# A change to a kernel

A Trainium2 kernel in Tile for eight cores. Each change is traced through the code before it is run; then its result is given, and at the end why.

## The inputs

From the reference program:

~~~python
D_MODEL = 1024
BATCH = 1
SEQ = 1024
DEPTH = 1
D_MIX = D_MODEL
DIFF_WIDTH = D_MIX // 2
DIFF_HEADS = 4
DIFF_QK_DIM = 64
DIFF_V_DIM = DIFF_WIDTH // DIFF_HEADS
NSA_WIDTH = D_MIX - DIFF_WIDTH
NSA_HEADS = 8
NSA_HEAD_DIM = NSA_WIDTH // NSA_HEADS
NSA_KV_HEADS = 2
NSA_GROUP = NSA_HEADS // NSA_KV_HEADS
CMP_BLOCK = 32
CMP_STRIDE = 16
CMP_HIDDEN = 256
SEL_BLOCK = 64
SEL_TOPK = 8
N_LOCAL_BLOCKS = 2
FORCE_BONUS = 1000.0
WINDOW = 512
Q_BLOCK = 128
SEL_Q_BLOCK = 32
RMS_EPS = 1e-6
NEG_BIG = -1e30
COL_DIFF_Q = DIFF_HEADS * 2 * DIFF_QK_DIM
COL_DIFF_K = DIFF_HEADS * 2 * DIFF_QK_DIM
COL_DIFF_V = DIFF_WIDTH
COL_DIFF_Z = DIFF_WIDTH
COL_NSA_Q = NSA_WIDTH
COL_NSA_KV = 6 * NSA_KV_HEADS * NSA_HEAD_DIM
COL_NSA_Z = NSA_WIDTH
COL_NSA_GATE = 3 * NSA_HEADS
IN_COLS = COL_DIFF_Q + COL_DIFF_K + COL_DIFF_V + COL_DIFF_Z + COL_NSA_Q + COL_NSA_KV + COL_NSA_Z + COL_NSA_GATE
kernel_name = 'hymba_diffattn_nsa_block'
_drawn_inputs = setup_float32
def setup_float32(seed: int = 0) -> dict:
    key = jax.random.key(0)
    ks = jax.random.split(key, 20)
    f32 = jnp.float32
    nrm = lambda k, shape, s: jax.random.normal(k, shape, f32) * s
    return {
        'x': nrm(ks[0], (BATCH, SEQ, D_MODEL), 1.0),
        'norm_g': 1.0 + nrm(ks[1], (DEPTH, D_MODEL), 0.02),
        'w_in': nrm(ks[2], (DEPTH, D_MODEL, IN_COLS), D_MODEL ** -0.5),
        'diff_q_norm_g': 1.0 + nrm(ks[3], (DEPTH, DIFF_QK_DIM), 0.02),
        'diff_k_norm_g': 1.0 + nrm(ks[4], (DEPTH, DIFF_QK_DIM), 0.02),
        'diff_lambda_q1': nrm(ks[5], (DEPTH, DIFF_QK_DIM), 0.1),
        'diff_lambda_k1': nrm(ks[6], (DEPTH, DIFF_QK_DIM), 0.1),
        'diff_lambda_q2': nrm(ks[7], (DEPTH, DIFF_QK_DIM), 0.1),
        'diff_lambda_k2': nrm(ks[8], (DEPTH, DIFF_QK_DIM), 0.1),
        'diff_subln_g': 1.0 + nrm(ks[9], (DEPTH, DIFF_V_DIM), 0.02),
        'nsa_q_norm_g': 1.0 + nrm(ks[10], (DEPTH, NSA_HEAD_DIM), 0.02),
        'nsa_k_norm_g': 1.0 + nrm(ks[11], (DEPTH, 3, NSA_HEAD_DIM), 0.02),
        'cmp_pos': nrm(ks[12], (DEPTH, 2, CMP_BLOCK, NSA_HEAD_DIM), 0.1),
        'cmp_w1': nrm(ks[13], (DEPTH, 2, CMP_BLOCK * NSA_HEAD_DIM, CMP_HIDDEN), (CMP_BLOCK * NSA_HEAD_DIM) ** -0.5),
        'cmp_b1': nrm(ks[14], (DEPTH, 2, CMP_HIDDEN), 0.01),
        'cmp_w2': nrm(ks[15], (DEPTH, 2, CMP_HIDDEN, NSA_HEAD_DIM), CMP_HIDDEN ** -0.5),
        'w_out': nrm(ks[16], (DEPTH, D_MIX, D_MODEL), D_MIX ** -0.5),
    }
def setup_float32(seed=0):
    import zlib
    import numpy as np
    out = dict(_drawn_inputs(seed))
    spreads = {}
    factors = {'norm_g': 3.926,
     'diff_q_norm_g': 7.458,
     'diff_k_norm_g': 8.0,
     'diff_lambda_q1': 200.0,
     'diff_lambda_q2': 2.972,
     'diff_lambda_k2': 4.558,
     'diff_subln_g': 23.568,
     'nsa_q_norm_g': 8.0,
     'nsa_k_norm_g': 8.0,
     'cmp_pos': 5.695,
     'cmp_b1': 36.641}
    for name, (base, spread) in spreads.items():
        noise = np.random.default_rng([zlib.crc32(name.encode()), seed]).standard_normal(out[name].shape)
        drawn = base * np.exp(spread * noise) if base else spread * noise
        out[name] = __import__('jax').numpy.asarray(drawn.astype(out[name].dtype))
    for name, factor in factors.items():
        out[name] = (out[name] * factor).astype(out[name].dtype)
    return out
def setup_inputs():
    return {k: jnp.asarray(v).astype(jnp.bfloat16) for k, v in setup_float32(0).items()}
~~~

## The kernel

This version passes the check below. Parts that the changes do not touch are left out, as marked.

~~~python
import collections
import functools
import itertools
from contextlib import ExitStack
import numpy as np
import concourse.bass as bass
import concourse.tile as tile
from concourse import mybir
from concourse.kernels.custom_comms.operand import DstId, remote_transfer
from concourse.libnrt import PhysicalAddress, logical_to_physical_core_id
from concourse.replica_groups import get_dma_mask_from_physical
F16, BF16, F32 = mybir.dt.float16, mybir.dt.bfloat16, mybir.dt.float32
ACT = mybir.ActivationFunctionType
OP = mybir.AluOpType
AX = mybir.AxisListType
EPS = 1e-6
BIG = 32768.0
KA = 128
C_DQ, C_DK, C_DV, C_KSW, C_KCV, C_VSW, C_NQ, C_NZ, C_NG, C_DZ, C_END = (
    0, 256, 512, 768, 896, 1024, 1152, 1408, 1664, 1688, 1944)
T_ID, T_BIG, T_BD, T_C4, T_W4, T_CMP, T_END = 0, 128, 256, 384, 512, 640, 1144
M_W, M_C, M_D, M_END = 0, 128, 640, 1152
NEG = -1e30
def input_shard_spec():
    return {}
def _rows(b0, b1):
    while b0 < b1:
        n = min(b1 - b0, {0: 4, 1: 1, 2: 2, 3: 1}[b0 % 4])
        yield b0, b0 + n
        b0 += n
def _peer(arm, r):
    phys = logical_to_physical_core_id(arm.logical - arm.logical % 8 + r, arm.node_id_4)
    return PhysicalAddress.from_phys(phys, node_id=arm.node_id_4)
def _tables():
# ... lines 35 to 45 left out
    for j in range(4):
# ... lines 47 to 50 left out
        s16[j, :, T_C4:T_C4 + 128] = np.tile(neg(posn[:, None] <= qpos[None, :]), (1, 4))
        s16[j, :, T_W4:T_W4 + 128] = np.tile(neg(posn[:, None] > qpos[None, :]), (1, 4))
        late = np.where(posn[None, :] <= qpos[:, None], 0.0, NEG)
        msk[j, :, M_W:M_W + 128] = np.tile(np.where(posn[None, :] > qpos[:, None], 0.0, NEG), (4, 1))
        msk[j, :, M_C + 384:M_C + 512] = np.tile(late, (4, 1))
# ... lines 56 to 61 left out
        f32[j, :, 0:32] = np.tile(np.eye(32), (4, 1))
        cs, ss = 16 * np.arange(63)[:, None], 64 * np.arange(16)[None, :]
        f32[j, :63, 32:48] = (cs < ss + 64) & (cs + 32 > ss)
        for T in range(2):
            tt = (128 * (4 * T + np.arange(4))[:, None] + qpos[None, :]).reshape(128)
# ... lines 67 to 72 left out
        f32[j, :, 112] = np.tile(qpos >= 31, 4)
# ... lines 74 to 83 left out
def kernel(tc, ins, outs):
# ... lines 85 to 94 left out
    MM = nc.tensor.matmul
    nc.scalar.preload_act_table_set("natural_log_exp_and_others")
    groups = [list(range(8))]
    with tc.sbuf_pool(name="cst", bufs=1) as cst, tc.sbuf_pool(name="wk", bufs=2) as wk, \
            ExitStack() as stk:
        ps = None
        def T(shape, dt, name):
            return cst.tile(shape, dt, name=name)
        def one_ps(dt=F32, name="one"):
            return ps.tile([128, 512 if dt == F32 else 1024], dt, name=name, tag="one")
        def sm_ps(dt=F32, name="sm"):
            return ps.tile([128, 512 if dt == F32 else 1024], dt, name=name, tag="one")
        def acc_ps(name="acc"):
            return ps.tile([128, 512], F32, name=name, tag="acc", bufs=3)
# ... lines 109 to 112 left out
        wt = cst.tile([128, 8, C_END], BF16, name="wt", tag="w")
        c16 = T([128, T_END], F16, "c16")
        c32 = T([128, 120], F32, "c32")
        cm16 = T([128, M_END], BF16, "cm16")
        pr = T([16, 128], BF16, "pr")
        pr2 = T([9, 128], BF16, "pr2")
        ac(pr[8:16, :], ins["norm_g"][0].rearrange("(t p) -> t p", p=128))
        posv = ins["cmp_pos"][0].rearrange("v (s r) d -> s r v d", r=4)
        ac(pr[0:8, :].rearrange("s (v d) -> s v d", v=2).unsqueeze(1), posv[:, bass.ds(jj, 1), :, :])
        for Th in range(2):
            sp(xb[:, Th:Th + 1, :], xr[:, bass.ds(jj, 1), Th, :])
        sp(c16[:, 0:T_C4], t16[:, 0, 0:T_C4])
        for k, ap in ((0, ins["diff_q_norm_g"][0:1]), (1, ins["diff_k_norm_g"][0:1]),
                      (2, ins["nsa_q_norm_g"][0:1]), (4, ins["nsa_k_norm_g"][0, 0:1])):
            ld(pr2[k:k + 1, :].rearrange("o (v d) -> o v d", v=2), ap.unsqueeze(1).to_broadcast([1, 2, 64]))
        ld(pr2[3:4, :].rearrange("o (v d) -> o v d", v=2), ins["nsa_k_norm_g"][0:1, 1:3])
        ld(pr2[5:9, :], ins["cmp_b1"][0].rearrange("v (h p) -> (v h) p", p=128))
        def wload(dst, n, off):
            sp(wt[:, :, dst:dst + n], w_in[:, :, bass.ds(off, n)])
# ... lines 132 to 138 left out
        for kv in range(2):
            sp(w1[64 * kv:64 * kv + 64].unsqueeze(1), w1v[kv][:, bass.ds(jj, 1), :, :])
        wload(C_VSW, 64, 2944 + g64)
        wload(C_VSW + 64, 64, 3200 + g64)
# ... lines 143 to 155 left out
        def loads_1():
            wload(C_NQ, 256, 2048 + gg * 256)
        def loads_2(q):
            wload(C_DQ, 256, gg * 256)
            q(wt[:, :, C_NZ:C_NZ + 256], w_in[:, :, bass.ds(3328 + gg * 256, 256)])
            q(wt[:, :, C_NG:C_NG + 24], w_in[:, :, 3840:3864])
            q(w2[:], ins["cmp_w2"][0].rearrange("v (h p) d -> p v h d", p=128))
        def loads_3(q):
            q(c16[:, T_C4:].unsqueeze(1), t16[:, bass.ds(jj, 1), T_C4:])
            q(cm16[:].unsqueeze(1), tmk[:, bass.ds(jj, 1), :])
            q(fl(qW[64:96]).unsqueeze(1), tqn[:, bass.ds(gg, 1), :])
            q(kWf[64:96, :], tkn[:, :])
            q(wt[:, :, C_DZ:C_DZ + 256], w_in[:, :, bass.ds(1536 + gg * 256, 256)])
            q(c32[:].unsqueeze(1), t32[:, bass.ds(jj, 1), :])
            for c in range(4):
                q(kDf[64:96, c, :], tkn[:, :])
            q(qD[64:96].rearrange("p h b i -> p (h b i)").unsqueeze(1), tqd[:, bass.ds(gg, 1), :])
            q(fl(qS[64:96]).unsqueeze(1), tqn[:, bass.ds(gg, 1), :])
            q(kSf[64:96, :], tkn[:, :])
            q(sgb[:], ins["diff_subln_g"][0:1, :].to_broadcast([128, 128]))
            for k, n in enumerate(("diff_lambda_q1", "diff_lambda_k1", "diff_lambda_q2", "diff_lambda_k2")):
                q(lamv[:, k, :], ins[n][0:1, :].to_broadcast([128, 64]))
        zeros = T([128, 384], F16, "zeros")
        nc.vector.memset(zeros[:], 0.0)
# ... lines 180 to 183 left out
        mCmp = c16[:, T_CMP:T_CMP + 504]
        ident, bigI, bd64 = c16[:, T_ID:T_ID + 128], c16[:, T_BIG:T_BIG + 128], c16[:, T_BD:T_BD + 128]
        hs = T([128, 4, 64], F16, "hs")
        nc.gpsimd.memset(hs[:, :, 63:64], 0.0)
# ... lines 188 to 199 left out
        EN = mybir.EngineType
        STT = nc.vector.scalar_tensor_tensor
        TT = nc.vector.tensor_tensor
# ... lines 203 to 223 left out
        def xsq(b, dve=False):
            sq = wk.tile([128, 1024], F16, name="sq")
            if dve:
                nc.vector.tensor_tensor_reduce(sq[:], xb[:, b, :], xb[:, b, :], 1.0, 0.0, OP.mult, OP.add, ssq[:, b:b + 1])
            else:
                nc.scalar.activation(sq[:], xb[:, b, :], ACT.Square, accum_out=ssq[:, b:b + 1])
        def xrx(b):
            nc.scalar.activation(rx[:, b:b + 1], ssq[:, b:b + 1], ACT.Ln, bias=epsb[:, 1:2], scale=1.0 / 1024)
            nc.scalar.activation(rx[:, b:b + 1], rx[:, b:b + 1], ACT.Exp, scale=-0.5)
        def xtp(b):
            xrx(b)
            dg = wk.tile([128, 128], F16, name="dg")
            nc.scalar.activation(dg[:], ident, ACT.Copy, scale=rx[:, b:b + 1])
            tps[b] = [one_ps(name="tp") for _ in range(2)]
            for dt in range(8):
                MM(tps[b][dt // 4][:, dt % 4 * 128:dt % 4 * 128 + 128], xb[:, b, dt * 128:dt * 128 + 128], dg[:],
                   start=True, stop=True)
        def xev(b, k):
            TT(xT[:, 4 * k:4 * k + 4, b, :], tps[b][k][:].rearrange("p (t q) -> p t q", t=4),
               gvf[:, 8 + 4 * k:12 + 4 * k].unsqueeze(2).to_broadcast([128, 4, 128]), OP.mult)
        own = lambda dt: xT[:, dt].rearrange("p b q -> p (b q)")
        def proj(c0, n, rhs, pt=None, k0=0):
            pt = pt or (acc_ps() if c0 != C_KCV else one_ps())
            for k in range(k0, n // 256):
                for dt in range(8):
                    MM(pt[:, 256 * k:256 * k + 256], wt[:, dt, c0 + 128 * k:c0 + 128 * k + 128], rhs(dt), start=dt == 0, stop=dt == 7)
            return pt[:, :n]
        def vproj(c0, n):
            pt = one_ps()
            for t in range(2):
                for dt in range(8):
                    MM(pt[:, n * t:n * t + n], xT[:, dt, t, :], wt[:, dt, c0:c0 + n], start=dt == 0, stop=dt == 7)
            return pt[:, :2 * n]
        def square(pt, n):
            q2 = wk.tile([128, 512], BF16, name="q2")
            nc.scalar.activation(q2[:, :n], pt, ACT.Square)
            return q2
        def rstd(q2, n):
            s_ = one_ps(name="sp")
            MM(s_[:, :n], bd64, q2[:, :n], start=True, stop=True)
            rs = wk.tile([128, 512], F32, name="rs")
            nc.scalar.activation(rs[:, :n], s_[:, :n], ACT.Ln, bias=epsb[:, 0:1])
            nc.scalar.activation(rs[:, :n], rs[:, :n], ACT.Exp, scale=-0.5)
            return rs
        def sigmoid(e, eng=nc.vector):
            eng.tensor_scalar(e, e, 1e18, 1.0, OP.min, OP.add)
            nc.scalar.activation(e, e, ACT.Ln)
            nc.scalar.activation(e, e, ACT.Exp, scale=-1.0)
        def group_gather(land, mine, vland=None, vmine=None):
            sem = next(sems)
# ... lines 274 to 304 left out
            def wait():
                for arm in tc.SwitchCoreId([EN.Pool], n=256):
                    if arm.logical % 8 == 0:
                        total = sum(bin(get_dma_mask_from_physical(_peer(arm, k).phys, _peer(arm, 0).phys)).count("1")
                                    for k in range(8))
                        cc.wait_inc(sem, total, acquire=[land[:]])
# ... lines 311 to 313 left out
        def warm_up(n, warm=warm):
            for _ in range(n):
                MM(warm[:, 0:384], zeros[:, 0:128], zeros[:, 0:384], start=True, stop=True)
        warm_up(12)
        prp = one_ps(name="prp")
        MM(prp[:, 0:16], pr[:, :], ident[0:16, 0:16], start=True, stop=True)
        warm_up(5)
        xsq(1, True)
# ... lines 322 to 333 left out
        for k, dst in enumerate((kvA, kvB)):
            TT(dst[:].rearrange("p (m s) -> p m s", s=4), pt.rearrange("p (m s) -> p m s", s=4),
               gvf[:, 4 * k:4 * k + 4].unsqueeze(1).to_broadcast([128, 64, 4]), OP.add)
        pk = proj(C_KSW, 256, own)
        q2k = square(pk, 256)
        hp_ = [one_ps(name="hps%d" % kv) for kv in range(2)]
        for ht in range(2):
            for s in range(8):
                src = kvA if s < 4 else kvB
                for kv in range(2):
                    sl = slice(64 * kv, 64 * kv + 64)
                    MM(hp_[kv][:, 64 * ht:64 * ht + 63], w1[sl, s, 128 * ht:128 * ht + 128],
                       src[sl, :].rearrange("p (m s) -> p s m", s=4)[:, s % 4, s // 4:s // 4 + 63],
                       start=s == 0, stop=s == 7)
        for kv in range(2):
            nc.vector.tensor_copy(hs[:, 2 * kv:2 * kv + 2, 0:63],
                                  hp_[kv][:, 0:128].rearrange("p (k m) -> p k m", k=2)[:, :, 0:63])
        nc.vector.memset(wt[0:1, 0, C_NQ:C_NQ + 2], 0.0)
        group_gather(land1, hs[:].rearrange("p k m -> p (k m)"))
        loads_1()
        pv = vproj(C_VSW, 128)
        prp = one_ps(name="prp")
        MM(prp[:, 0:9], pr2[:, :], ident[0:9, 0:9], start=True, stop=True)
        nc.vector.tensor_copy(gv2[:, 0:9], prp[:, 0:9])
        nc.vector.tensor_scalar(gk[:], gv2[:, 1:5], 8.0, None, OP.mult)
        e2k = T([128, 256], F16, "e2k")
        rsk = rstd(q2k, 256)
        STT(e2k[:], pk, gk[:, 2:3], rsk[:, :256], OP.mult, OP.mult)
        nc.vector.memset(wt[0:1, 0, C_DQ:C_DQ + 2], 0.0)
        nc.scalar.copy(e2v[:, :, :, 0:64], pv.rearrange("p (t h d) -> p t h d", t=2, h=2))
        group_gather(land2, e2k[:], vSW, e2v)
        loads_2(sp)
        pdk = proj(C_DK, 512, own)
        q2d = square(pdk, 512)
        pdv = vproj(C_DV, 256)
        e3k = T([128, 512], F16, "e3k")
        rsd = rstd(q2d, 512)
        STT(e3k[:], pdk, gk[:, 0:1], rsd[:], OP.mult, OP.mult)
        nc.vector.memset(c16[0:1, T_C4:T_C4 + 2], 0.0)
        nc.scalar.copy(e3v[:, :, :, 0:128], pdv.rearrange("p (t h d) -> p t h d", t=2, h=2))
        group_gather(land3, e3k[:], vD, e3v)
        loads_3(sp)
        pnq = proj(C_NQ, 512, own)
        q2n = square(pnq, 512)
        hq = one_ps(name="hq")
        for j in range(4):
            MM(hq[:, 0:256], ident, land1[:, j, :], start=j == 0, stop=j == 3)
        u = T([128, 2, 256], F32, "u")
        TT(u[:, 0, :].rearrange("p (k m) -> p k m", k=4), hq[:, 0:256].rearrange("p (k m) -> p k m", k=4),
           gv2[:, 5:9].unsqueeze(2).to_broadcast([128, 4, 64]), OP.add)
        nc.scalar.activation(u[:, 1, :], u[:, 0, :], ACT.Exp, scale=-1.0)
        pdq_ = acc_ps()
        proj(C_DQ, 256, own, pdq_)
        l2 = lambda sl: land2[sl].rearrange("p j (b i) -> p b j i", b=8)
        sigmoid(u[:, 1, :])
        rsn = rstd(q2n, 512)
        pdq = proj(C_DQ, 512, own, pdq_, 1)
        hT = T([128, 2, 2, 64], F16, "hT")
        TT(hT[:].rearrange("p a b m -> p (a b m)"), u[:, 0, :], u[:, 1, :], OP.mult)
        nc.vector.tensor_copy(kW[0:64], l2(slice(64, 128)))
        for h in range(4):
            sl, c0 = slice(64 * (h % 2), 64 * (h % 2) + 64), 256 * (h // 2)
            v = lambda a: a.rearrange("p (b i) -> p b i", i=32)
            STT(qS[0:64, :, h, :], v(pnq[sl, c0:c0 + 256]), gv2[sl, 2:3], v(rsn[sl, c0:c0 + 256]), OP.mult, OP.mult)
        q2q = square(pdq, 512)
        nc.vector.tensor_copy(qW[0:64], qS[0:64])
        later = collections.deque()
        zD = T([128, 2, 256], F32, "zD")
        zN = T([128, 2, 256], F32, "zN")
        gz = T([128, 2, 256], F16, "gz")
        seen = T([128, 2], F16, "seen")
        zn16 = T([128, 2, 256], F16, "zn16")
        gN = T([128, 2, 3, 4], F32, "gN")
        zst = {}
        def zproj(key, c0, n, t):
            pt = one_ps(name="zps")
            for dt in range(8):
                MM(pt[:, :n], xT[:, dt, t, :], wt[:, dt, c0:c0 + n], start=dt == 0, stop=dt == 7)
            th = wk.tile([128, 280], F32, name="th", bufs=4)
            zc = wk.tile([128, 256], F32, name="zc", bufs=4)
            nc.scalar.activation(th[:, :n], pt[:, :n], ACT.Exp, scale=-1.0)
            nc.scalar.copy(zc[:], pt[:, 0:256])
            zst[key] = zc, th
        def clamp(key):
            e = zst[key][1][:, :280 if key[0] == "n" else 256]
            nc.vector.tensor_scalar(e, e, 1e18, 1.0, OP.min, OP.add)
        def zsig(key):
            e = zst[key][1][:, :280 if key[0] == "n" else 256]
            nc.scalar.activation(e, e, ACT.Ln)
            nc.scalar.activation(e, e, ACT.Exp, scale=-1.0)
        def zfin_n(Th):
            zc, th = zst["n", Th]
            nc.gpsimd.tensor_tensor(zN[:, Th, :], th[:, 0:256], zc[:], OP.mult)
            nc.gpsimd.tensor_copy(gN[:, Th].unsqueeze(2),
                                  th[:, 256:280].rearrange("p (c g h) -> p c g h", c=3, g=2)[:, :, bass.ds(gg, 1), :])
        def zfin_d(Th):
            zc, th = zst["d", Th]
            zd = zD[:, Th, :].rearrange("p (h d) -> p h d", h=2)
            nc.gpsimd.tensor_tensor(zD[:, Th, :], th[:, 0:256], zc[:], OP.mult)
            nc.gpsimd.tensor_tensor(zd, zd, sgf[:].unsqueeze(1).to_broadcast([128, 2, 128]), OP.mult)
        def row_max(dst, lq, kf, tiles):
            for k, (o, e, m) in enumerate(tiles):
                n = 128 * (e - o)
                S = one_ps(name="S")
                MM(S[:, 0:n], lq, kf[0:KA, 128 * o:128 * e], start=True, stop=True)
                d = dst[:, k:k + 1]
                if m is None:
                    nc.vector.tensor_reduce(d, S[:, 0:n], AX.X, OP.max)
                else:
                    scr = wk.tile([128, 512], BF16, name="scr")
                    nc.vector.tensor_tensor_reduce(scr[:, 0:n], S[:, 0:n], cm16[:, m:m + n], 1.0, -3e38, OP.add, OP.max, d)
                yield 0.53 * n, 1.05 * n + 70
        nms = {n: T([128, 8, 2], F16, "nm" + n) for n in "wsd"}
        done_max = set()
        def max_row(name, Th, put):
            nm = nms[name][:, 4 * Th:4 * Th + 4]
            if Th:
                TT(nm[:, :, 0:1], nm[:, :, 0:1], nm[:, :, 1:2], OP.max)
            yield (0, 1500 if (name, Th) == ("s", 1) else 200)
            mr = one_ps(name="mr")
            for k in range(4):
                MM(mr[96:97, 128 * k:128 * k + 128], nm[:, k, 0:1], ident, start=True, stop=True)
            yield
            put(mr[96:97, :])
            done_max.add((name, Th))
            yield
        def nsa_max(kf, qt, win, name, Th):
            for b in range(4 * Th, 4 * Th + 4):
                if b < 4:
                    tiles = [(0, b + 1, M_C + 384 - 128 * b)]
                elif win:
                    tiles = [(b - 4, b, M_W), (b, b + 1, M_C + 384)]
                else:
                    tiles = [(0, 4, None), (4, b + 1, M_C + 384 - 128 * (b - 4))]
                yield from row_max(nms[name][:, b], qt[0:KA, b].rearrange("p h i -> p (h i)"), kf, tiles)
            yield from max_row(name, Th, lambda r: nc.scalar.mul(
                qt[96:97, 4 * Th:4 * Th + 4].rearrange("p b h i -> p (b h i)"), r, -1.0))
        def diff_max(Th):
            for c in range(4):
                yield from row_max(nms["d"][:, 4 * Th + c], qDf[0:KA, c, 128 * Th:128 * Th + 128], kDf[:, c],
                                   [(0, 4, None), (4, 8, M_D)] if Th else [(0, 4, M_D)])
            yield from max_row("d", Th, lambda r: nc.scalar.mul(
                qDf[96:97, :, 128 * Th:128 * Th + 128], r.rearrange("p (h q) -> p h q", h=4), -1.0))
        def run(g):
            for _ in g:
                pass
        def flush():
            while later:
                later.popleft()()
        def weave(main, side, ahead):
            pe = dve = 0.0
            for cost in main:
                pe += (cost or (200, 0))[0]
                if later:
                    d = later.popleft()()
                    if d:
                        dve = max(dve, pe) + d
                while dve - pe < ahead:
                    cost = next(side, side)
                    if cost is side:
                        break
                    p, d = cost or (200, 200)
                    pe += p
                    dve = max(dve, pe) + d
        zproj(("n", 0), C_NZ, 280, 0)
        kcp = one_ps(name="kcp")
        for ht in range(2):
            MM(kcp[0:64, 0:63], w2[:, 0, ht, :], hT[:, 0, ht, 0:63], start=ht == 0, stop=ht == 1)
        for ht in range(2):
            MM(kcp[0:63, 64:128], hT[:, 1, ht, 0:63], w2[:, 1, ht, :], start=ht == 0, stop=ht == 1)
        k2 = wk.tile([64, 64], BF16, name="k2")
        nc.scalar.activation(k2[:, 0:63], kcp[0:64, 0:63], ACT.Square)
        zproj(("n", 1), C_NZ, 280, 1)
        ksp = one_ps(name="ksp")
        MM(ksp[0:64, 0:63], bd64[0:64, 0:64], k2[:, 0:63], start=True, stop=True)
        clamp(("n", 0))
        clamp(("n", 1))
        krs = wk.tile([64, 64], F32, name="krs")
        nc.scalar.activation(krs[:, 0:63], ksp[0:64, 0:63], ACT.Ln, bias=epsb[0:64, 0:1])
        nc.scalar.activation(krs[:, 0:63], krs[:, 0:63], ACT.Exp, scale=-0.5)
        kc = T([64, 64], F16, "kc")
        STT(kc[:, 0:63], kcp[0:64, 0:63], gk[0:64, 3:4], krs[:, 0:63], OP.mult, OP.mult)
        vc = T([64, 64], F16, "vc")
        nc.vector.tensor_copy(vc[0:63, :], kcp[0:63, 64:128])
        rsq = rstd(q2q, 512)
        zsig(("n", 0))
        zsig(("n", 1))
        w0 = nsa_max(kWf, qW, True, "w", 0)
        for _ in range(4):
            next(w0)
        for hd in range(2):
            for c in range(2):
                kcopy = nc.gpsimd.tensor_copy(
                    kD[0:64, 2 * hd + c], land3[64 * c:64 * c + 64, :, 256 * hd:256 * hd + 256].rearrange(
                        "p j (b i) -> p b j i", b=8))
        with tc.issue_after(kcopy.ins):
            nc.gpsimd.tensor_copy(kS[0:64], l2(slice(0, 64)))
        pc16 = T([128, 8, 63], F16, "pc16")
        sc = one_ps(name="sc")
        MM(sc[:, 0:504], bigI, mCmp, start=True, stop=True)
        for b in range(8):
            MM(sc[:, 63 * b:63 * b + 63], qS[0:64, b].rearrange("p h i -> p (h i)"), kc[:, 0:63],
               start=False, stop=True, skip_group_check=True)
        sc3 = sc[:, 0:504].rearrange("p (b c) -> p b c", b=8)
        cm = T([128, 8], F32, "cm")
        nc.vector.tensor_reduce(cm[:], sc3, AX.X, OP.max, negate=True)
        run(w0)
        zproj(("d", 0), C_DZ, 256, 0)
        pc, cs = T([128, 8, 63], F32, "pc"), T([128, 8], F32, "cs")
        def pc_exp():
            for b in range(8):
                nc.scalar.activation(pc[:, b, :], sc3[:, b, :], ACT.Exp, bias=cm[:, b:b + 1], accum_out=cs[:, b:b + 1])
                if b % 4 == 3:
                    yield 0, 0
        for c in range(2):
            sl = slice(64 * c, 64 * c + 64)
            STT(qDf[0:64, c::2], pdq[sl].rearrange("p (h n) -> p h n", h=2), gv2[sl, 0:1],
                rsq[sl].rearrange("p (h n) -> p h n", h=2), OP.mult, OP.mult)
        ims = T([64, 256], F32, "ims")
        score = T([128, 2, 16], F32, "score")
        top = T([128, 2, 8], F32, "top")
        rep = T([128, 2, 16], F32, "rep")
        selb = T([128, 2, 16], F16, "selb")
        def selection():
            nc.vector.reciprocal(cs[:], cs[:])
            TT(cs[:, 0:1], cs[:, 0:1], c32[:, 112:113], OP.mult)
            TT(pc[:], pc[:], cs[:].unsqueeze(2).to_broadcast([128, 8, 63]), OP.mult)
            nc.gpsimd.tensor_copy(pc16[:], pc[:])
            yield
            im = sm_ps(name="im")
            for b in range(8):
                MM(im[0:63, 32 * b:32 * b + 32], pc[:, b, :], c32[:, 0:32], start=True, stop=True)
            nc.vector.tensor_copy(ims[0:63, :], im[0:63, 0:256])
            yield
            ip = sm_ps(name="ip")
            for Th in range(2):
                MM(ip[:, 16 * Th:16 * Th + 16], ims[0:63, 128 * Th:128 * Th + 128], c32[0:63, 32:48], start=True, stop=True)
            fs = lambda t: t[:].rearrange("p t s -> p (t s)")
            TT(fs(score), ip[:, 0:32], c32[:, 48:80], OP.mult)
            TT(fs(score), fs(score), c32[:, 80:112], OP.add)
            for Th in range(2):
                nc.vector.max(top[:, Th, :], score[:, Th, :])
                nc.vector.match_replace(rep[:, Th, :], top[:, Th, :], score[:, Th, :], -5.0e4)
            nc.vector.tensor_scalar(fs(selb), fs(rep), -4.0e4, -30000.0, OP.is_gt, OP.mult)
            yield
            sp_ = [sm_ps(F16, "selT") for _ in range(2)]
            for Th in range(2):
                nc.tensor.transpose(sp_[Th][0:16, 0:128], selb[:, Th, :], ident)
            for Th, copy in ((0, nc.vector.tensor_copy), (1, nc.scalar.copy)):
                copy(qS[64:80, 4 * Th:4 * Th + 4], sp_[Th][0:16, 0:128].rearrange("p (b i) -> p b i", i=32).unsqueeze(2)
                     .to_broadcast([16, 4, 4, 32]))
            yield
        lp = T([128, 2, 64], F32, "lp")
        nc.gpsimd.tensor_tensor(lp[:], lamv[:, 0::2, :], lamv[:, 1::2, :], OP.mult)
        sgf = T([128, 128], F32, "sgf")
        nc.gpsimd.tensor_scalar(sgf[:], sgb[:], 0.8, None, OP.mult)
        ls = T([128, 4], F32, "ls")
        lam = T([128, 1], F32, "lam")
        def lambda_():
            for k in range(2):
                nc.scalar.activation(lp[:, k, :], lp[:, k, :], ACT.Copy, accum_out=ls[:, k:k + 1])
            nc.scalar.activation(ls[:, 2:4], ls[:, 0:2], ACT.Exp)
            yield 0, 200
            STT(lam[:], ls[:, 2:3], 0.8 - 0.6, ls[:, 3:4], OP.add, OP.subtract)
            yield 0, 100
        onsa = T([128, 2, 256], F32, "onsa")
        pcT = T([64, 4, 8, 32], F16, "pcT")
        gated = []
        def o_cmp():
            tp = sm_ps(F16, "tp")
            for b in range(8):
                nc.tensor.transpose(tp[0:63, 128 * b:128 * b + 128], pc16[:, b, :], ident)
            nc.scalar.copy(pcT[0:63].rearrange("p h b i -> p b h i"), tp[0:63, :].rearrange("p (b h i) -> p b h i", b=8, h=4))
            yield
            pt = sm_ps(name="oc")
            for Th in range(2):
                for h in range(4):
                    MM(pt[:, 256 * Th + 64 * h:256 * Th + 64 * h + 64],
                       pcT[0:63, h, 4 * Th:4 * Th + 4, :].rearrange("p b i -> p (b i)"), vc[0:63, :], start=True, stop=True)
            def gate():
                gated.append(True)
                for Th in range(2):
                    for h in range(4):
                        c = slice(64 * h, 64 * h + 64)
                        nc.scalar.activation(onsa[:, Th, c], pt[:, 256 * Th + 64 * h:256 * Th + 64 * h + 64], ACT.Copy,
                                             scale=gN[:, Th, 0, h:h + 1])
            later.append(gate)
            yield
        def pack(items):
            tiles, used, cur = [], 0, []
            for key, n in items:
                if used + n > 512:
                    tiles.append((used, cur))
                    used, cur = 0, []
                cur.append((key, used))
                used += n
            tiles.append((used, cur))
            return tiles
        def attend(Th, win, score, mix):
            items = []
            for kb in range(4 * Th + 4):
                lo, hi = max(kb, 4 * Th), min(kb + 5 if win else 8, 4 * Th + 4)
                items.append(((kb, lo, hi), (hi - lo) * 128))
            for used, its in pack(items):
                S = sm_ps(name="ST")
                P = wk.tile([128, 512], F16, name="P", bufs=6)
                first = True
                for (kb, lo, hi), off in its:
                    sv = S[:, off:off + (hi - lo) * 128].rearrange("p (h b i) -> p h b i", h=4, i=32)
                    for blk, m in ((kb, mC4), (kb + 4 if win else -1, mW4)):
                        if lo <= blk < hi:
                            MM(sv[:, :, blk - lo, :], bigI, m.rearrange("p (h i) -> p h i", h=4), start=first, stop=True,
                               skip_group_check=True)
                            first = False
                    score(sv, kb, lo, hi, first)
                    first = False
                nc.scalar.activation(P[:, 0:used], S[:, 0:used], ACT.Exp)
                pend.append(functools.partial(mix_all, mix, P, its))
                yield 0.56 * used + (pend.popleft()() if len(pend) > 3 else 0), 0
        pend = collections.deque()
        def mix_all(mix, P, its):
            return sum(mix(P, off, kb, lo, hi) for (kb, lo, hi), off in its)
        def at_end(f):
            last = pend.pop()
            def both():
                cost = last()
                f()
                return cost
            pend.append(both)
        def nsa_out(kf, qt, br, win, name, Th, done):
            acc = acc_ps("o" + name)
            def score(sv, kb, lo, hi, first):
                MM(sv, kf[0:KA, 128 * kb:128 * kb + 128], qt[0:KA, lo:hi].rearrange("p b h i -> p h b i"),
                   start=first, stop=True, skip_group_check=True)
            def mix(P, off, kb, lo, hi):
                if win and Th and kb == 0:
                    MM(acc[:, 0:260], ident, zeros[:, 0:260], start=True, stop=True, skip_group_check=True)
                pieces = list(_rows(lo - 4 * Th, hi - 4 * Th))
                for m0, m1 in pieces:
                    for h in range(4):
                        c0 = off + 32 * ((hi - lo) * h + m0 + 4 * Th - lo)
                        MM(acc[32 * m0:32 * m1, 65 * h:65 * h + 65], P[:, c0:c0 + 32 * (m1 - m0)],
                           vSW[:, kb % 4, kb // 4, br, :], start=kb == 0 and h == 0 and not (win and Th), stop=True,
                           skip_group_check=True)
                return 60 * 4 * len(pieces)
            yield from attend(Th, win, score, mix)
            at_end(lambda: later.append(lambda: done(acc)))
        def combine(acc, Th):
            if not gated:
                later.append(lambda: combine(acc, Th))
                return
            a = acc[:, 0:260].rearrange("p (h d) -> p h d", h=4)
            li = wk.tile([128, 4], F32, name="li")
            nc.vector.reciprocal(li[:].unsqueeze(2), a[:, :, 64:65])
            nc.vector.tensor_tensor(li[:], li[:], gN[:, Th, 2, :], OP.mult)
            tmp = wk.tile([128, 4, 64], F32, name="tmp")
            for h in range(4):
                nc.scalar.activation(tmp[:, h, :], a[:, h, 0:64], ACT.Copy, scale=li[:, h:h + 1])
            o = onsa[:, Th, :].rearrange("p (h d) -> p h d", h=4)
            nc.gpsimd.tensor_tensor(o, o, tmp[:], OP.add)
            nc.gpsimd.tensor_tensor(zn16[:, Th, :], onsa[:, Th, :], zN[:, Th, :], OP.mult)
            nc.gpsimd.tensor_tensor(gz[:, Th, :].rearrange("p (h d) -> p h d", h=4),
                                    zN[:, Th, :].rearrange("p (h d) -> p h d", h=4),
                                    gN[:, Th, 1, :].unsqueeze(2).to_broadcast([128, 4, 64]), OP.mult)
            return 200
        def finish(acc, Th, dst):
            a = acc[:, 0:260].rearrange("p (h d) -> p h d", h=4)
            li = wk.tile([128, 4], F32, name="li")
            nc.vector.reciprocal(li[:].unsqueeze(2), a[:, :, 64:65])
            tmp = wk.tile([128, 256], F16, name="tmps")
            TT(tmp[:].rearrange("p (h d) -> p h d", h=4), a[:, :, 0:64], li[:].unsqueeze(2).to_broadcast([128, 4, 64]), OP.mult)
            TT(tmp[:], tmp[:], gz[:, Th, :], OP.mult)
            TT(dst[:], tmp[:], zn16[:, Th, :], OP.add)
        def diff_out(Th, od_out, done):
            accs = [acc_ps("oD%d" % hd) for hd in range(2)]
            def score(sv, kb, lo, hi, first):
                for c in range(4):
                    MM(sv[:, c], kDf[0:KA, c, 128 * kb:128 * kb + 128], qD[0:KA, c, lo:hi],
                       start=first and c == 0, stop=True, skip_group_check=True)
            def mix(P, off, kb, lo, hi):
                for m0, m1 in _rows(lo, hi):
                    for hc in range(4):
                        hd, c = divmod(hc, 2)
                        c0 = off + 32 * ((hi - lo) * hc + m0 - lo)
                        MM(accs[hd][32 * (m0 - 4 * Th):32 * (m1 - 4 * Th), 129 * c:129 * c + 129],
                           P[:, c0:c0 + 32 * (m1 - m0)], vD[:, kb % 4, kb // 4, hd, :],
                           start=kb == 0 and c == 0, stop=True, skip_group_check=True)
                return 75 * 4 * len(list(_rows(lo, hi)))
            yield from attend(Th, False, score, mix)
            a = [t[:, 0:258].rearrange("p (c d) -> p c d", c=2) for t in accs]
            li = wk.tile([128, 2, 2], F32, name="liD")
            od = wk.tile([128, 2, 128], F32, name="od")
            so = wk.tile([128, 4], F32, name="so")
            t1 = wk.tile([128, 2, 128], F32, name="t1")
            def inverse():
                for hd in range(2):
                    nc.vector.reciprocal(li[:, hd, :].unsqueeze(2), a[hd][:, :, 128:129])
                nc.vector.tensor_scalar(li[:, :, 1], li[:, :, 1], lam[:], None, OP.mult)
                for r in range(2):
                    if Th:
                        nc.vector.tensor_scalar(t1[:, r, :], a[r][:, 1, 0:128], li[:, r, 1:2], None, OP.mult)
                    else:
                        nc.scalar.activation(t1[:, r, :], a[r][:, 1, 0:128], ACT.Copy, scale=li[:, r, 1:2])
            def difference():
                for r in range(2):
                    STT(od[:, r, :], a[r][:, 0, 0:128], li[:, r, 0:1], t1[:, r, :], OP.mult, OP.subtract)
                    t2 = wk.tile([128, 128], F32, name="t2")
                    if Th:
                        nc.vector.tensor_tensor_reduce(t2[:], od[:, r, :], od[:, r, :], 1.0, 0.0, OP.mult, OP.add, so[:, r:r + 1])
                    else:
                        nc.scalar.activation(t2[:], od[:, r, :], ACT.Square, accum_out=so[:, r:r + 1])
                if Th == 0:
                    scale()
                    return 500
            def scale():
                nc.scalar.activation(so[:, 2:4], so[:, 0:2], ACT.Ln, bias=epsb[:, 1:2], scale=1.0 / 128)
                nc.scalar.activation(so[:, 2:4], so[:, 2:4], ACT.Exp, scale=-0.5)
                if Th == 0:
                    nc.gpsimd.tensor_tensor(od[:].rearrange("p r d -> p (r d)"), od[:].rearrange("p r d -> p (r d)"), zD[:, Th, :], OP.mult)
            def norm():
                for r in range(2):
                    if Th:
                        STT(od_out[:, 128 * r:128 * r + 128], od[:, r, :], so[:, 2 + r:3 + r], zD[:, Th, 128 * r:128 * r + 128],
                            OP.mult, OP.mult)
                    else:
                        nc.gpsimd.tensor_scalar(od_out[:, 128 * r:128 * r + 128], od[:, r, :], so[:, 2 + r:3 + r], None, OP.mult)
                done()
            at_end(lambda: later.extend((inverse, difference, scale, norm) if Th else (inverse, difference, norm)))
        waits = {}
        def send(src, name):
            sem = next(sems)
            inc = cc.remote_dma_broadcast_einops(recv[name][:], src, remote_sem=sem, rearrange="R (S a) f -> S (R a) f")
            waits[name] = sem, inc
        def receive(name):
            sem, inc = waits[name]
            cc.wait_inc(sem, inc, acquire=[recv[name][:]])
            return recv[name]
# ... lines 771 to 774 left out
        def out_part(Th, r, k0, copies=(nc.vector.tensor_copy, nc.vector.tensor_copy)):
            oT = [wk.tile([128, 2, 16, 4], F16, name="oT%d" % f, bufs=4) for f in range(2)]
            tp = [sm_ps(F16, "tpo") for _ in dict.fromkeys(copies)]
            for f in range(2):
                nc.tensor.transpose(tp[f % len(tp)][:, 128 * f:128 * f + 128], r[:, 128 * f:128 * f + 128], ident)
            for f, copy in enumerate(copies):
                copy(oT[f][:].rearrange("p k a j -> p k j a"),
                     tp[f % len(tp)][:, 128 * f:128 * f + 128].rearrange("p (g j a) -> p g j a", g=2, j=4))
            yield
            def products(c):
                n = 256 if Th else 512
                if (Th, c) not in pos:
                    pos[Th, c] = (acc_ps if Th else one_ps)(name="po")
                    if Th:
                        for nh in range(2):
                            MM(pos[Th, c][64 * nh:64 * nh + 64, 0:n], ident[:, 64 * nh:64 * nh + 64],
                               outw["x"][:, Th, n * c:n * c + n], start=True, stop=True, skip_group_check=True)
                for k in (0, 2, 1, 3):
                    for nh in range(2):
                        MM(pos[Th, c][64 * nh:64 * nh + 64, 0:n], oT[k % 2][:, k // 2].rearrange("p a j -> p (a j)"),
                           outw["w"][:, k0 + k, 512 * nh + n * c:512 * nh + n * c + n], start=Th + k0 + k == 0, stop=True,
                           skip_group_check=True)
            yield products
        def store(every, wait, Th, c0, c1):
            wait()
            with tc.If(pid == 0):
                for nh in range(2):
                    nc.sync.dma_start(ov[Th][:, :, 512 * nh + c0:512 * nh + c1], every[64 * nh:64 * nh + 64])
        def write0(c):
            res = T([128, 256], BF16, "res0%d" % c)
            TT(res[:], pos[0, 0][:, 256 * c:256 * c + 256], outw["x"][:, 0, 256 * c:256 * c + 256], OP.add)
            return res
        def leave0(c, res):
            store(everys[c], gather_first(everys[c], res[:]), 0, 256 * c, 256 * c + 256)
        def write1(products):
            res = [T([128, 256], BF16, "res1%d" % c) for c in range(2)]
            waits = []
            for c in range(2):
                products(c)
                if c:
                    nc.scalar.copy(res[c][:], pos[1, c][:, 0:256])
                else:
                    nc.vector.tensor_copy(res[c][:], pos[1, c][:, 0:256])
                waits.append(gather_first(everys[2 + c], res[c][:]))
            for c in range(2):
                store(everys[2 + c], waits[c], 1, 256 * c, 256 * c + 256)
        def fin_s0(acc):
            finish(acc, 0, oN0)
            send(oN0[:], "rN0")
        def fin_s1(acc):
            finish(acc, 1, oN1)
            send(oN1[:], "rN1")
        def out0():
            n = list(out_part(0, receive("rN0"), 4, (nc.vector.tensor_copy, nc.scalar.copy)))[-1]
            yield
            n(0)
            yield
            leave0(0, write0(0))
            half = write0(1)
            yield
            leave0(1, half)
            yield
        def out1():
            products = list(out_part(1, receive("rD1"), 0, (nc.scalar.copy, nc.scalar.copy)))[-1]
            yield
            products(0)
            products(1)
            yield
        early = []
        def out0_d():
            early.extend(out_part(0, receive("rD0"), 0, (nc.vector.tensor_copy, nc.vector.tensor_copy)))
            yield 150, 450
        chain = itertools.chain
        def zn(Th):
            zfin_n(Th)
        def zd(Th):
            zsig(("d", Th))
            zfin_d(Th)
# ... lines 853 to 855 left out
        def late_out():
            outw["w"] = woT = cst.tile([128, 8, C_END], BF16, name="woT", tag="w")
            sp(woT[:, :, 0:1024], w_out.rearrange("(k p) n -> p k n", p=128))
            outw["x"] = xres = T([128, 2, 512], BF16, "xres")
            for Th in range(2):
                for nh in range(2):
                    sp(xres[64 * nh:64 * nh + 64, Th, :], x[bass.ds(pid * 64 + 512 * Th, 64), 512 * nh:512 * nh + 512])
        def zdp(Th):
            if Th:
                zproj(("d", Th), C_DZ, 256, Th)
            later.extend((lambda: clamp(("d", Th)), lambda: zd(Th)))
            if Th == 1:
                late_out()
            yield
        sel = selection()
        def step(g):
            next(g)
            yield
        oc, d0, w1m, d1m = o_cmp(), diff_max(0), nsa_max(kWf, qW, True, "w", 1), diff_max(1)
        def do(text):
            named = {"d": d0, "z": zd_, "s": sel, "o": oc, "w": w1m, "l": lm, "x": d1m, "p": px}
            for k in text:
                yield next(named[k], None)
        px, lm = pc_exp(), lambda_()
        run(zdp(0))
        zd_ = zdp(1)
        smax = nsa_max(kSf, qS, False, "s", 1)
        side = chain(do("dpdpdzdwdswdwdwwswowlwwowwsxxxslx"), nsa_max(kSf, qS, False, "s", 0), d1m,
                     out0_d(), itertools.islice(smax, 9))
        def after(key, make):
            while key not in done_max:
                next(side, None)
            if key not in (("d", 0), ("s", 1)):
                flush()
            yield from make()
        main = chain(
            nsa_out(kWf, qW, 1, True, "w", 0, lambda a: combine(a, 0)),
            after(("d", 0), lambda: diff_out(0, oD0, lambda: send(oD0[:], "rD0"))),
            after(("w", 1), lambda: nsa_out(kWf, qW, 1, True, "w", 1, lambda a: combine(a, 1))),
            after(("s", 0), lambda: nsa_out(kSf, qS, 0, False, "s", 0, fin_s0)),
            after(("d", 1), lambda: diff_out(1, oD1, lambda: send(oD1[:], "rD1"))))
        weave(main, side, 700)
# ... lines 898 to 905 left out
        fill = out0()
        for k, _ in enumerate(after(("s", 1), lambda: nsa_out(kSf, qS, 0, False, "s", 1, fin_s1))):
            if k == 2:
                next(fill)
# ... lines 910 to 927 left out
~~~

## The check

Each version is built for the chip and then run in the instruction-level simulator with its race detector on. The run must end, and the outputs must be finite and agree with the reference within bounds. A version can fail by a data race, a semaphore race, a deadlock, NaN or inf, wrong values, a read of memory that it has not written, or a refusal by the build. The simulator fills memory that was never written with NaN and refuses most reads of bytes that still belong to an earlier tile. Tile gives a tile its slot at its first write; tiles of one tag take their slots in the order in which the code first writes them, while other ready work may be reordered; a deadlock over slots is found when the kernel is built.

## Change 1, to the kernel above

~~~diff
--- before.py
+++ after.py
@@ -535,16 +535,16 @@
             MM(sc[:, 63 * b:63 * b + 63], qS[0:64, b].rearrange("p h i -> p (h i)"), kc[:, 0:63],
                start=False, stop=True, skip_group_check=True)
         sc3 = sc[:, 0:504].rearrange("p (b c) -> p b c", b=8)
-        cm = T([128, 8], F32, "cm")
-        nc.vector.tensor_reduce(cm[:], sc3, AX.X, OP.max, negate=True)
+        cm, cmf = T([128, 8], F16, "cm"), T([128, 8], F32, "cmf")
+        nc.vector.tensor_reduce(cmf[:], sc3, AX.X, OP.max, negate=True)
+        nc.vector.tensor_scalar(cm[:], cmf[:], 60000.0, None, OP.min)
         run(w0)
         zproj(("d", 0), C_DZ, 256, 0)
+        MM(sc[:, 0:504], ident, cm[:].unsqueeze(2).to_broadcast([128, 8, 63]), start=False, stop=True, skip_group_check=True)
         pc, cs = T([128, 8, 63], F32, "pc"), T([128, 8], F32, "cs")
         def pc_exp():
-            for b in range(8):
-                nc.scalar.activation(pc[:, b, :], sc3[:, b, :], ACT.Exp, bias=cm[:, b:b + 1], accum_out=cs[:, b:b + 1])
-                if b % 4 == 3:
-                    yield 0, 0
+            nc.scalar.activation(pc[:].rearrange("p b c -> p (b c)"), sc[:, 0:504], ACT.Exp)
+            yield 0, 0
         for c in range(2):
             sl = slice(64 * c, 64 * c + 64)
             STT(qDf[0:64, c::2], pdq[sl].rearrange("p (h n) -> p h n", h=2), gv2[sl, 0:1],
@@ -555,8 +555,9 @@
         rep = T([128, 2, 16], F32, "rep")
         selb = T([128, 2, 16], F16, "selb")
         def selection():
+            nc.vector.tensor_reduce(cs[:], pc[:], AX.X, OP.add)
+            nc.vector.tensor_scalar(cs[:], cs[:], 1e-30, None, OP.max)
             nc.vector.reciprocal(cs[:], cs[:])
-            TT(cs[:, 0:1], cs[:, 0:1], c32[:, 112:113], OP.mult)
             TT(pc[:], pc[:], cs[:].unsqueeze(2).to_broadcast([128, 8, 63]), OP.mult)
             nc.gpsimd.tensor_copy(pc16[:], pc[:])
             yield
~~~

### Trace

1. Hunks in order.
   - Hunk 1a: `cm` becomes an F16 [128, 8] tile and a new F32 tile `cmf` takes the negated row maxima. A `tensor_scalar` with `OP.min` 60000 writes `cm` from `cmf`.
   - Hunk 1b: after `run(w0)` and `zproj(("d", 0), ...)`, one matmul adds `cm`, broadcast over 63 columns, into `sc[:, 0:504]` (PSUM, tag "one").
   - Hunk 1c: `pc_exp` becomes one Exp over 504 columns, without bias or `accum_out`, and yields once instead of twice.
   - Hunk 2: `selection` sums `pc` into `cs` on VectorE, floors it at 1e-30 and takes the reciprocal. The multiply by `c32[:, 112:113]` is gone.

2. Names and first reads. `cmf` is written by `tensor_reduce` from `sc3` before the `tensor_scalar` reads it, and `cm` is written in full (8 columns, 128 partitions) before the matmul reads it. The same-engine read of `cmf` right after its write needs a semaphore on VectorE; these are ordinary tiles, so Tile places it. `cs` lost its ACT writer, so who writes it first? `nc.vector.tensor_reduce(cs[:], pc[:], AX.X, OP.add)` does, all 8 columns, ahead of the floor and the reciprocal.

3. Generator counts. The script is `do("dpdpdzdwdswdwd...")`. The first `p` runs the Exp and yields `(0, 0)`. The second `p` resumes `px`, which ends, so `next(named[k], None)` gives None, and `weave` uses `cost or (200, 200)`. Only the time estimate changes. The first `s` comes at position 10, after both `p`s, so the trace order is Exp on `pc`, then the reduce on `pc`. If `after(("d", 0), ...)` drains `side` instead, the order is unchanged.

4. PSUM state of `sc`. The mask matmul `MM(sc[:, 0:504], bigI, mCmp, start=True, stop=True)` clears the bank's bits and sets them for columns 0 to 503 in all four quadrants. The eight score matmuls, columns 0..62, 252..314 for b=4, and 441..503 for b=7, add with `start=False`. Does the new matmul add or overwrite? No other `start=True` reaches this bank while `sc` is live, since two live tiles never share a bank. The Trainium skill's PSUM page says a matmul without `first_mm` adds where the bit is set, and a VectorE read does not alter bits. It adds. By the same page, hardware allows a synchronised read in mid-accumulation, which the reduce now is.

5. Order on `sc`. VectorE reads `sc3`, and the new matmul writes the same bank afterwards. The matmul also needs `cm`, which comes from `cmf`, which comes from that read, so the write follows the read through data. The Exp reads `sc` after the matmul by the tracked write-to-read dependency. No two engines are left unordered in that bank.

6. Slots and a possible cycle. `sc` was already held from the mask matmul until `pc_exp`, with the S tiles, `mr` and `zps` first written in between; its last reader is still that Exp. The matmul waits on two VectorE operations traced before `run(w0)`, and these need only matmuls traced earlier still. `cm` and `cmf` sit in `cst` under their own names with one slot each. No loop of waits forms.

7. Operand legality. The stationary `ident` is F16 [128, 128] and the moving operand is F16, 8 by 63 = 504 elements with inner step 0, which dim 0 and two free steps can encode. The output is 504 fp32 = 2016 bytes, inside one 2 KiB bank. The output view is flat while the moving view is 3-D; the Trainium skill does not say whether the builder objects, and element counts agree. `pc[:].rearrange("p b c -> p (b c)")` is contiguous, 504 against 504. The additive reduction writes F32, so no low-precision accumulation arises. Growth is 48 bytes of payload per partition.

8. Rounding of valid rows. The q and k gains are near 8 after a factor of 8, so scores reach a few hundred. F16 spacing is 0.25 between 256 and 512, so `cm` is off by at most 0.125 there. The same `cm` value goes to all 63 columns of one (row, b), and `cs` is summed from the resulting `pc`, so the factor exp(error) cancels. The largest exponential is within about 0.88 to 1.13, the sum is at least 0.88, and the 1e-30 floor is idle.

9. Rows with no visible block: b = 0 and qpos below 31, which `f32[j, :, 112] = np.tile(qpos >= 31, 4)` used to zero. What zeroes them now? It depends on the size of `bigI @ mCmp`. The lines that fill `T_BIG` and `T_CMP`, and the body of `neg`, are left out in `_tables`.
   - If the product is about -2^30 (BIG in both factors), then `cmf` is about 1.07e9, the min gives 60000 (59,968 or 60,000 in F16, finite), and the entries become about -1.0737e9 + 6e4. Exp gives exactly 0, the sum is 0, the floor gives 1e-30, the reciprocal is 1e30, and 0 times 1e30 is 0. The result matches the old zeroing, without inf.
   - If the product were only -32768, `cmf` would be near 32568, the clamp idle, and these rows would get weights that sum to 1, a wrong value.

10. Which size do the printed lines support? `ident` is available beside `bigI`, and an F16 mask of -32768 could be added through `ident` alone. A separate 128-column `bigI` table is useful only where the product must exceed F16 range. The clamp at 60000 is likewise idle unless a masked maximum passes -60000. This favours the first case, though no printed line proves it.

11. Masked entries in rows that see some block: -2^30 + score + `cm` stays hugely negative and Exp gives 0, as before. Clamping at 60000 never touches valid rows, whose negated maxima lie within hundreds. For selection, `pc` normalised is the same to fp32 rounding, and rows without blocks feed 0 into `im`, as with the flag.

12. Weighing. Ordering, slots, accumulation bits and operand sizes close. The riskiest new access is the late accumulating matmul into `sc`, closed by `start=False` on bits set by the mask matmul and by its dependence on `cm`. The residual risk is the unseen mask magnitude, which would give wrong values in the first 31 positions, and then a refusal of the mixed-rank matmul views. The forecast is that the version passes.

Verdict before the run: it passes the check (chance of passing: 77 in 100).

### Result

The version passed the check.

## Why change 1 passed

A near version produced NaN or inf:

~~~text
concourse.bass_interp.WorkerFailure: Worker process crashed during simulation: 1 (exit code 1), 2 (exit code 1), 3 (exit code 1), 4 (exit code 1), 5 (exit code 1), 6 (exit code 1), 7 (exit code 1), 8 (exit code 1)
Worker 1 raised bass_rust.NonfiniteError: cm_1859 has 2016 nonfinite elements, 3.125%
(The other workers' errors are in this exception's `raised`, and on stderr.)
~~~

From that version to this one:

~~~diff
--- before.py
+++ after.py
@@ -536,6 +536,7 @@
                start=False, stop=True, skip_group_check=True)
         sc3 = sc[:, 0:504].rearrange("p (b c) -> p b c", b=8)
-        cm = T([128, 8], F16, "cm")
-        nc.vector.tensor_reduce(cm[:], sc3, AX.X, OP.max, negate=True)
+        cm, cmf = T([128, 8], F16, "cm"), T([128, 8], F32, "cmf")
+        nc.vector.tensor_reduce(cmf[:], sc3, AX.X, OP.max, negate=True)
+        nc.vector.tensor_scalar(cm[:], cmf[:], 60000.0, None, OP.min)
         run(w0)
         zproj(("d", 0), C_DZ, 256, 0)
@@ -556,6 +557,6 @@
         def selection():
             nc.vector.tensor_reduce(cs[:], pc[:], AX.X, OP.add)
+            nc.vector.tensor_scalar(cs[:], cs[:], 1e-30, None, OP.max)
             nc.vector.reciprocal(cs[:], cs[:])
-            TT(cs[:, 0:1], cs[:, 0:1], c32[:, 112:113], OP.mult)
             TT(pc[:], pc[:], cs[:].unsqueeze(2).to_broadcast([128, 8, 63]), OP.mult)
             nc.gpsimd.tensor_copy(pc16[:], pc[:])
~~~

The riskiest place is a row that sees no compressed block. Every entry of `sc3` there is the mask plus a score, so its negated maximum is about the mask's size. `nc.vector.tensor_scalar(cm[:], cmf[:], 60000.0, None, OP.min)` bounds it in F32 before the F16 store; 60000 = 1875 × 32 is exact in F16.

The near version stored the maximum straight into F16 `cm`, and the message names that tile. Its 2016 elements are 32 × 63, and 128 × 504 = 64512 gives 3.125%: likely the broadcast operand of the new matmul, with 32 bad entries, that is 8 positions × 4 heads in worker 1. The negated maximum in those rows is therefore beyond F16's largest value, 65504.

That also settles the sum: a masked entry plus 60000 is still below about -5500, so Exp gives 0. The row sum is 0, and `nc.vector.tensor_scalar(cs[:], cs[:], 1e-30, None, OP.max)` keeps the reciprocal finite; 0 × 1e30 is 0, which the removed `c32[:, 112:113]` multiply used to enforce. The near version lacked this floor too, but stopped at `cm` first, so that failure is not run.

The rule deciding the near case, that nonfinite elements read from `cm` end the run, comes from the message. By the PSUM skill page, the added matmul accumulates because it has `start=False` on set bits.

On a chip. No chip run of this version is shown, and a pass in the simulator leaves that open.

The trace in hindsight. The forecast was right. Step 9 decided it, by following an unseen row through clamp, Exp, floor and reciprocal; its mask size rested on left-out `_tables`, and step 10 guessed it from the clamp and `bigI`. The near run settles that doubt as far as needed: the negated masked maximum exceeds F16 range, so the -32768 case is out; the exact 1.07e9 remains unprinted. The pass settles step 7's question about the flat output and 3-D operand.

Step 7 is false in "Growth is 48 bytes": `cm` was 32 bytes and the pair is 16 + 32 = 48, so payload grows by 16. Step 9 is false in "59,968 or 60,000": F16 steps by 32 there and 60000 is exact.

To carry over. When a row maximum is moved into F16 so that a matmul can subtract it, trace a fully masked row: check that the store is bounded below 65504, that the masked entries still underflow, and that the zero sum is floored before its reciprocal.
